# A change to a kernel

A Trainium2 kernel in raw Bass. Each change is traced through the code before it is run; then its result is given, and at the end why.

## The inputs

From the reference program:

~~~python
D_MODEL = 1024
BATCH = 1
SEQ = 512
DEPTH = 2
DEC_BATCH = 1
DEC_SEQ = 64
PAST_LEN = 256
CHUNK = 64
Q_BLOCK = 128
N_HEADS = 8
Q_LORA = 256
KV_LORA = 128
NOPE_DIM = 64
ROPE_DIM = 32
V_DIM = 64
QK_DIM = NOPE_DIM + ROPE_DIM
ATTN_W = N_HEADS * V_DIM
POOL_W = D_MODEL - ATTN_W
POOL_WINDOWS = (2, 4, 8, 16)
POOL_GROUPS = len(POOL_WINDOWS)
POOL_GC = POOL_W // POOL_GROUPS
POOL_HIST = max(POOL_WINDOWS) - 1
IN_W = Q_LORA + KV_LORA + ROPE_DIM + POOL_W
MIX_W = ATTN_W + POOL_W
D_FF = 128 * ((8 * D_MODEL // 3 + 127) // 128)
N_EXPERTS = 8
TOP_K = 2
D_EXPERT = D_FF // 2
N_DENSE = (DEPTH + 1) // 2
N_MOE = DEPTH // 2
ROPE_THETA = 10000.0
EPS = 1e-6
ATTN_SCALE = QK_DIM ** -0.5
NEG_INF = -1e30
kernel_name = 'hymba_mla_pool_stream_step'
~~~

The reference program's inputs, by name, type and shape:

~~~text
x_prompt: float32 [1, 512, 1024]
x_sample: float32 [1, 64, 1024]
c_prompt: float32 [1, 1024]
c_sample: float32 [1, 1024]
cache_ckv: float32 [2, 1, 256, 128]
cache_krope: float32 [2, 1, 256, 32]
state_pool: float32 [2, 1, 15, 512]
g_mix: float32 [2, 1024]
g_ffn: float32 [2, 1024]
w_ada: float32 [2, 1024, 6144]
b_ada: float32 [2, 6144]
w_in: float32 [2, 1024, 928]
g_q_lat: float32 [2, 256]
g_kv_lat: float32 [2, 128]
w_uq: float32 [2, 256, 768]
w_ukv: float32 [2, 128, 1024]
g_qn_nope: float32 [2, 64]
g_qn_rope: float32 [2, 32]
g_kn_nope: float32 [2, 64]
g_kn_rope: float32 [2, 32]
w_pool: float32 [2, 4, 128, 128]
pool_scale: float32 [2, 512]
w_out: float32 [2, 1024, 1024]
w_ffn_gate: float32 [1, 1024, 2816]
w_ffn_up: float32 [1, 1024, 2816]
w_ffn_down: float32 [1, 2816, 1024]
w_router: float32 [1, 1024, 8]
b_router: float32 [1, 8]
w_exp_gate: float32 [1, 8, 1024, 1408]
w_exp_up: float32 [1, 8, 1024, 1408]
w_exp_down: float32 [1, 8, 1408, 1024]
~~~

## The kernel

This version passes the check below. Parts that the changes do not touch are left out, as marked.

~~~python
from contextlib import ExitStack
import concourse.bass as bass
from concourse import mybir
ALU = mybir.AluOpType
ACT = mybir.ActivationFunctionType
F32 = mybir.dt.float32
U32 = mybir.dt.uint32
F32R = mybir.dt.float32r
AX = mybir.AxisListType
P = 128
D = 1024
KD = D // P
T_P, T_S = 512, 64
T = T_P + T_S
HALF = T // 2
DEPTH = 2
PAST = 256
CHUNK = 64
NH = 8
Q_LORA, KV_LORA = 256, 128
NOPE, ROPE, VD = 64, 32, 64
QK = NOPE + ROPE
LAT = Q_LORA + KV_LORA + ROPE
POOL_G = 4
HIST = 15
N_EXP = 8
F_EXP = 1408
KF = F_EXP // P
W_GU = (512, 512, 384)
W_DN = 512
GRP_T = 3
GRP = GRP_T * P
MAX_OVER = 2
# ... lines 34 to 39 stand in the diff
NORM_N = T // NORM_T
N_DENSE_PARTS = 2
# ... lines 42 to 44 left out
TILES = [(t * P, min(P, T - t * P)) for t in range((T + P - 1) // P)]
KEYS = T_P + PAST + T_S
KTILES = [(t * P, min(P, KEYS - t * P)) for t in range((KEYS + P - 1) // P)]
NT, NKT = len(TILES), len(KTILES)
EXT = HIST + T_P + HIST + T_S
S_AT = HIST + T_P
SLOTS = 5
SLOT = 2 * KF * P
# ... lines 53 to 59 left out
S_BUF, P_BUF = 3, 2
# ... lines 61 to 87 left out
for kind, _ in EVENTS:
# ... lines 89 to 95 left out
def build(nc, d, o):
    with ExitStack() as ctx:
        def sb(name, shape, dt=F32):
            return ctx.enter_context(nc.sbuf_tensor(name, shape, dt))
        def sem(name):
            return ctx.enter_context(nc.semaphore(name))
        PS = ctx.enter_context(nc.psum_tensor("PS", [P, 8, 512], F32))
        big = sb("big", [P, SLOTS * SLOT + KD * T])
        ring = big[:, 0:SLOTS * SLOT].rearrange("p (s n) -> p s n", s=SLOTS)
        x = sb("x", [P, KD, T])
        hT = big[:, SLOTS * SLOT:].rearrange("p (k t) -> p k t", k=KD)
# ... lines 107 to 113 left out
        ident = sb("ident", [P, P])
        ones = sb("ones", [P, P])
        eps = sb("eps", [P, 1])
        cs = sb("cs", [P, 2, NT, ROPE])
        ptab = sb("ptab", [P, POOL_G, 16])
        gmix = sb("gmix", [P, DEPTH, 2, KD])
        glat = sb("glat", [P, DEPTH, 3])
# ... lines 121 to 127 stand in the diff
        topi = sb("topi", [P, NT, 8], U32)
        topf = sb("topf", [P, NT, 8])
# ... lines 130 to 142 stand in the diff
        tab = sb("tab", [P, 16], U32)
# ... lines 144 to 152 stand in the diff
        work = msb("work", [P, NH * (T + KEYS) + NKT * 512])
# ... lines 154 to 159 stand in the diff
        uE = msb("uE", [P, POOL_G, EXT])
        win = msb("win", [P, 2, EXT])
        rstd = msb("rstd", [P, T])
# ... lines 163 to 193 left out
        hg_hi = sb("hg_hi", [P, KD, GRP], F32R)
        hg_lo = sb("hg_lo", [P, KD, GRP], F32R)
        mt_hi = sb("mt_hi", [P, KF, GRP], F32R)
        mt_lo = sb("mt_lo", [P, KF, GRP], F32R)
        expert_ring = big[:, 0:MOE_SLOTS * MOE_SLOT].rearrange("p (s n) -> p s n", s=MOE_SLOTS)
        rest = big[:, MOE_SLOTS * MOE_SLOT:]
# ... lines 200 to 206 stand in the diff
        const_in, x_in = sem("const_in"), sem("x_in")
        past_in = sem("past_in")
        out_sem = sem("stored")
        slot_full = [sem(f"slot_full{i}") for i in range(SLOTS)]
        expert_full = [sem(f"expert_full{i}") for i in range(MOE_SLOTS)]
        setup = sem("setup")
        gains_set = sem("gains_set")
        silu_c = sem("silu_c")
        ada_done, row_done, modT_done, mod_done, amod_done = sem("ada_done"), sem("row_done"), sem("modT_done"), sem("mod_done"), sem("amod_done")
        lat_in, mod_in = [sem("lat_in0"), sem("lat_in1")], sem("mod_in")
        c_in, c_cleared, wpool_in = sem("c_in"), sem("c_cleared"), sem("wpool_in")
# ... lines 218 to 220 left out
        h_prompt, h_sample = sem("h_prompt"), sem("h_sample")
# ... lines 222 to 227 left out
        v_copied = sem("v_copied")
        s_done, max_done, exp_done, pT_done, pT_copied, pv_done, o_scaled, o_T, o_copied = (
            sem("s_done"), sem("max_done"), sem("exp_done"), sem("pT_done"), sem("pT_copied"), sem("pv_done"), sem("o_scaled"),
            sem("o_T"), sem("o_copied"))
        mask_in = sem("mask_in")
        y_done, x_done = sem("y_done"), sem("x_done")
        silu_done, mid_done, acc_done = (
            sem("silu_done"), sem("mid_done"), sem("acc_done"))
        h_split_hi, h_split_lo, dw_split_hi, dw_split_lo, mid_split_hi, mid_split_lo, dense_unit = (
            sem("h_split_hi"), sem("h_split_lo"), sem("dw_split_hi"), sem("dw_split_lo"), sem("mid_split_hi"), sem("mid_split_lo"),
# ... lines 238 to 247 stand in the diff
            sem("gsilu"), sem("gmid"), sem("m_T"), sem("m_hi"), sem("m_lo"), sem("y_copied"), sem("y_stored"))
        back_in, weighed, back_T, added = [sem(f"back_in{t}") for t in range(NT)], sem("weighed"), sem("back_T"), sem("added")
        act_chain, dve_chain, pool_chain = sem("act_chain"), sem("dve_chain"), sem("pool_chain")
# ... lines 251 to 257 stand in the diff
            if u < 2 * KF:
                return u // 2, u % 2 * D, D
# ... lines 260 to 268 stand in the diff
                self.eng, self.s, self.n = eng, s, 0
            def step(self, ins):
                ins.then_inc(self.s, 1)
                self.n += 1
            def sync(self):
                self.eng.wait_ge(self.s, self.n)
        @block.sync
        def _(sp):
# ... lines 277 to 304 left out
            def store_caches(l):
# ... lines 306 to 312 left out
                sp.dma_start(o["pool"][l, :, :, 0, :], uE[:, :, S_AT - HIST:S_AT]).then_inc(out_sem, 16)
                sp.dma_start(o["pool"][l, :, :, 1, :], uE[:, :, EXT - HIST:EXT]).then_inc(out_sem, 16)
            sp.dma_start(cT[:], d["c"]).then_inc(c_in, 16)
            sp.dma_start(ident[:], d["ident"]).then_inc(c_in, 16)
            for n in range(SLOTS):
                fill_ada(n)
            for dst, src in ((bada, "b_ada"), (gmix, "g_norm")):
                sp.dma_start(dst[:], d[src]).then_inc(mod_in, 16)
            sp.dma_start(x[:], d["x"]).then_inc(x_in, 16)
            for n in range(SLOTS, 2 * ADA_PARTS):
# ... lines 323 to 330 stand in the diff
                for j in range(2):
                    sp.dma_start(grow[:, l, j, :], d["g_rope"][l, j].partition_broadcast(P)).then_inc(const_in, 16)
# ... lines 333 to 338 left out
            sp.dma_start(work[QK:QKM, 0:NH * (T + KEYS)], d["chunk_mask"]).then_inc(mask_in, 16)
# ... lines 340 to 353 left out
            sp.wait_ge(out_sem, 16 * 6)
# ... lines 355 to 357 left out
            sp.dma_start(work[QK:QKM, 0:NH * (T + KEYS)], d["chunk_mask"]).then_inc(mask_in, 16)
            sp.dma_start(wpool[:], d["w_pool"][1]).then_inc(wpool_in, 16)
            sp.wait_ge(d_done, 4)
            sp.dma_start(uE[:, :, S_AT:S_AT + HIST], d["hist"][1]).then_inc(past_in, 16)
# ... lines 362 to 370 stand in the diff
                a, w = UNIT_AT[u], UNIT_COLS[u]
                if isinstance(e, int):
                    src = d["e_w"][e, a * P:(a + w) * P].rearrange("(p n) -> p n", p=P)
                else:
# ... lines 375 to 395 stand in the diff
                with sp.If(n_over > j):
                    e = sp.value_load(tab[0:1, 10 + j:11 + j], min_val=0, max_val=N_EXP - 1)
                    for u in range(UNITS_G):
                        expert_unit(e, u, (N_EXP + j) * UNITS_G + u - MOE_SLOTS + 1)
            for u in range(2):
                expert_unit(0, u, n_over * UNITS_G + N_EXP * UNITS_G + u - MOE_SLOTS + 1)
            for t, (at, n) in enumerate(TILES):
                sp.wait_ge(added, t + 1)
                sp.dma_start(o["y"][:, :, at:at + n], x[:, :, at:at + n]).then_inc(out_sem, 16)
            sp.wait_ge(out_sem, 16 * (6 * DEPTH + NT))
        @block.tensor
        def _(pe):
# ... lines 408 to 448 left out
            def mixer(l):
                def latents(t):
# ... lines 451 to 455 left out
                    for k in range(KD):
                        kind = f"t{k // 4}"
# ... lines 458 to 616 left out
            def ffn(l):
# ... lines 618 to 631 left out
                for e in range(N_DENSE_PARTS):
                    for u in range(2 if e == 0 else 0, DENSE_UNITS):
                        g = e * DENSE_UNITS + u
                        pe.wait_ge(dw_split_lo, g + 1)
                        if u < 2 * KF:
# ... lines 637 to 639 left out
                            bank, ks, n, a_hi, a_lo = 4 * (c % 2) + 2 * w, range(KD), KD, h_hi, h_lo
                        else:
# ... lines 642 to 651 left out
                            bank, ks, n, a_hi, a_lo = 2 * (m % 4), (range(6, KF) if j else range(6)), KF, mid_hi, mid_lo
                        for h in range(2):
                            for q, k in enumerate(ks):
# ... lines 655 to 689 stand in the diff
            def group(i):
                n = pe.value_load(tab[0:1, bass.ds(i, 1)], min_val=1, max_val=GRP_T)
# ... lines 692 to 696 left out
                for u, (w, c, j) in enumerate(EXPERT_UNITS):
                    if u in PAIR_AT:
                        q = PAIR_AT[u]
                        pe.wait_ge(gmid, i * 3 + q // 2 + 1)
                        pe.wait_ge(*((m_lo, i * N_TURNS + q) if q else (g_lo, (i + 1) * GRP_T)))
                    if u in ROWS_AT:
                        if ROWS_AT[u] == 0:
                            pe.wait_ge(m_lo, (i + 1) * N_TURNS)
                        turn_group(i + 1, ROWS_AT[u])
# ... lines 706 to 711 stand in the diff
                        if j == 0:
                            pe.wait_ge(gmid if c else gsilu, i * 3 + 3)
                        if c == 0:
                            pe.wait_ge(m_lo, i * N_TURNS + 2 * j + 2)
                    rows, cols = unit_rows(u)
# ... lines 717 to 733 left out
                    for t in range(GRP_T - 1, 0, -1):
                        with pe.If(n > t):
                            body(t)
                    body(0).then_inc(unit_done, 1)
# ... lines 738 to 744 stand in the diff
                        group(r * (N_EXP // 2) + q)
                n_over = pe.value_load(tab[0:1, 12:13], min_val=0, max_val=MAX_OVER)
# ... lines 747 to 775 left out
        def _(act):
# ... lines 777 to 795 left out
            def squares(n):
                act.activation(idle[:], eps[:], ACT.Sqrt)
                for m in range(KD):
# ... lines 799 to 804 left out
                    act.activation(sqx[:, m % 2, :] if m else rstd[:], x[:, m, :], ACT.Square).then_inc(squared, 1)
                    if n == 1 and 3 <= m < 6:
# ... lines 807 to 812 stand in the diff
                    squares(n)
                act.wait_ge(ms_done, n + 1)
                act.activation(rms[:, 0, :], PS[0:NORM_T, 6, 0:NORM_N], ACT.Sqrt, bias=eps[0:NORM_T, :], scale=1.0 / D).then_inc(rms_done, 1)
                act.wait_ge(mod_done, 6 * l + 3 * which + 2)
                act.wait_ge(amod_done, n + 1)
                for k in range(KD):
                    act.wait_ge(hn_done, KD * n + k + 1)
                    act.activation(hT[:, k, 0:T_P], hT[:, k, 0:T_P], ACT.Identity, bias=mod[:, l, 24 * which + k, 0:1],
                                   scale=amod[:, l, which, k, 0:1]).then_inc(h_prompt, 1)
# ... lines 822 to 837 left out
            def mixer(l):
# ... lines 839 to 865 left out
                for j in range(QKT):
                    n = TILES[j][1] if j < NT else KTILES[j - NT][1]
                    b0 = Q_BANK[j % 2]
# ... lines 869 to 924 left out
            def heads_out(l, j):
                at, n = TILES[j] if j < NT else KTILES[j - NT]
                dst = (qT if j < NT else kT)[0:QK, :, at:at + n]
                for h in range(2):
                    act.wait_ge(qk_T, 2 * (QKT * l + j) + h + 1)
                    src = PS[0:QK, 4 + (2 * j + h) % 2, :].rearrange("p (b t) -> p b t", b=4)[:, :, 0:n]
                    act.activation(dst[:, 4 * h:4 * h + 4, :], src, ACT.Copy,
                                   scale=g96[:, l, (0 if j < NT else 1):(1 if j < NT else 2)]).then_inc(qk_copied, 1)
            def ffn(l):
                for e in range(N_DENSE_PARTS):
                    for u in range(DENSE_UNITS):
# ... lines 936 to 940 left out
                        if u < 2 * KF and u % 2 == 1:
                            c, b0 = u // 2, 4 * (u // 2 % 2)
# ... lines 943 to 947 left out
                        if 2 <= u <= 2 * KF and u % 2 == 0:
                            c = u // 2 - 1
                            act.wait_ge(mid_done, e * KF + c + 1)
                            act.copy(mid_hi[:, c, :], mid[:, c % 2, :]).then_inc(mid_split_hi, 1)
# ... lines 952 to 955 left out
            def split_unit(i, u):
                i, u = i + u // UNITS_G, u % UNITS_G
                act.wait_ge(expert_full[u % MOE_SLOTS], (i * (UNITS_G // MOE_SLOTS) + u // MOE_SLOTS + 1) * 16)
                if not isinstance(i, int) or i or u >= 3:
# ... lines 960 to 968 stand in the diff
                    with act.If(n > 1):
                        for a in after:
                            act.wait_ge(*a)
                        op(GRP_T).then_inc(s, 1)
# ... lines 973 to 976 left out
                for u in range(UNITS_G):
# ... lines 978 to 983 left out
                    if u < 12 and u % 4 == 2:
                        c = u // 4
                        cols = W_GU[c]
                        left = [[(y_stored, (i + 1) * 16)], [], [(m_T, i * N_TURNS + 2)]][c]
                        wide(lambda q: act.activation(mg[:, c % 2, 0:q, 0:cols], PS[:, 0:q, 0:cols], ACT.Silu),
                             gsilu, *left, (unit_done, i * UNITS_G + u))
                    if u == 17:
# ... lines 991 to 1009 stand in the diff
                        group(r * (N_EXP // 2) + q)
                n_over = act.value_load(tab[0:1, 12:13], min_val=0, max_val=MAX_OVER)
# ... lines 1012 to 1031 left out
        def _(dve):
# ... lines 1033 to 1100 left out
            def mixer(l):
# ... lines 1102 to 1131 left out
                for j in range(QKT):
# ... lines 1133 to 1149 left out
                    if j < NT:
                        for g in range(2):
                            src = PS[0:n, b0 + g, 0:384].rearrange("p (h c) -> p h c", h=4)
# ... lines 1153 to 1172 left out
                def copy_probs(u):
# ... lines 1174 to 1178 left out
                    src, dst = PS[:, S_BUF + u % P_BUF, :], probT[:, u % P_BUF, :]
# ... lines 1180 to 1207 left out
                for m in range(KD):
                    dve.wait_ge(y_done, KD * l + m + 1)
                    add_gated(2 * (m % 3), l, m, 16, x_done)
                    if m:
# ... lines 1212 to 1220 stand in the diff
                chain.step(dve.tensor_tensor(logit[0:T_S, 4, :], v[0:T_S, 4, :], br[0:T_S, :], ALU.add))
                chain.sync()
# ... lines 1223 to 1229 left out
                dve.tensor_tensor(tw[:, :, 0:1], top[:, :, 1:2], top[:, :, 0:1], ALU.subtract).then_inc(tw_done, 1)
                chain.sync()
                each = lambda a: a.unsqueeze(1).to_broadcast([P, NT, N_EXP])
# ... lines 1233 to 1244 stand in the diff
                chain.sync()
                big = over[:, 2, :]
# ... lines 1247 to 1282 left out
                dve.tensor_copy(tab[:, 0:14], tabf[:, 0:14]).then_inc(tab_ready, 1)
                dve.wait_ge(top_done, 1)
                chain.step(dve.tensor_scalar(tw[:, :, 2:3], tw[:, :, 1:2], 1.0, None, ALU.add))
                chain.sync()
# ... lines 1287 to 1303 stand in the diff
                def wide(op, s, *after):
                    with dve.If(n > 1):
                        for a in after:
                            dve.wait_ge(*a)
                        op(GRP_T).then_inc(s, 1)
# ... lines 1309 to 1312 left out
                for u in range(UNITS_G):
# ... lines 1314 to 1321 left out
                                                         ALU.subtract), m_lo, (m_hi, i * N_TURNS + PAIR_AT[u] + 1))
                    if u in ROWS_AT:
# ... lines 1324 to 1336 stand in the diff
                n_over = dve.value_load(tab[0:1, 12:13], min_val=0, max_val=MAX_OVER)
                with dve.If(n_over > 0):
# ... lines 1339 to 1341 left out
                for t, (at, n) in enumerate(TILES):
                    for j in range(2):
                        dve.tensor_scalar(weigh[0:n, t, j, 0:n], ident[0:n, 0:n], tw[0:n, t, 3 - j:4 - j], None, ALU.mult).then_inc(weighed, 1)
# ... lines 1345 to 1355 left out
            def ffn(l):
# ... lines 1357 to 1361 left out
                for e in range(N_DENSE_PARTS):
                    for u in range(DENSE_UNITS):
# ... lines 1364 to 1366 left out
                        if turned:
                            c, b0 = u // 2 - 1, 4 * ((u // 2 - 1) % 2)
# ... lines 1369 to 1384 left out
                dve.memset(uE[:, :, 0:HIST], 0.0).then_inc(setup, 1)
# ... lines 1386 to 1391 stand in the diff
            modulation(0)
            for m in range(KD):
                sum_squares(0, m)
            modulation(1)
            for l in range(DEPTH):
                norm(2 * l)
                if l == 0:
                    dve.wait_ge(const_in, 16 * CONSTS)
# ... lines 1400 to 1406 left out
        def _(pool):
# ... lines 1408 to 1425 left out
            def windows(l):
                pool.wait_ge(setup, l + 1)
                pool.wait_ge(past_in, 64 * (l + 1))
                for b in range(POOL_G):
# ... lines 1430 to 1432 left out
                    src = uE[:, b, :]
                    for i in range(b + 1):
                        dst = win[:, (b + b - i) % 2, :]
# ... lines 1436 to 1439 left out
                        src = dst
                    pool.tensor_tensor(src[:, HIST:HIST + 16], src[:, HIST:HIST + 16], ptab[:, b, :], ALU.mult).then_inc(win_done, 1)
            def rope_keys(l):
                for j in range(NKT):
                    n = KTILES[j][1]
                    jj = j + NT
# ... lines 1446 to 1455 stand in the diff
                    pool.wait_ge(const_in, 16 * CONSTS)
                tables(l)
# ... lines 1458 to 1482 stand in the diff
                n = gather(i + 1)
                dst = y_dst.rearrange("(g t p) n -> g p t n", t=GRP_T, p=P)[bass.ds(i, 1)].rearrange("a p t n -> (a p) t n")
                with pool.If(n > 1):
                    pool.wait_ge(y_copied, i * 2 + 4)
                    pool.dma_start(dst, yg).then_inc(y_stored, 16)
                with pool.Else():
                    pool.wait_ge(y_copied, i * 2 + 4)
                    pool.dma_start(dst[:, 0:1, :], yg[:, 0:1, :]).then_inc(y_stored, 16)
            groups = pool.value_load(tab[0:1, 13:14], min_val=N_EXP, max_val=N_EXP + MAX_OVER)
            pool.wait_ge(y_stored, (groups + 1) * 16)
# ... lines 1493 to 1499 left out
def constants():
    import numpy as np
    inv = (1.0 / (10000.0 ** (np.arange(0, ROPE, 2, dtype=np.float32) / np.float32(ROPE)))).astype(np.float32)
    pos = np.concatenate([np.arange(T_P), PAST + np.arange(T_S), np.zeros(NT * P - T)]).astype(np.float32)
    ang = (pos[:, None] * inv[None, :]).astype(np.float32).astype(np.float64)
    c, s = np.cos(ang), np.sin(ang)
    cs = np.stack([np.concatenate([c, c], 1), np.concatenate([-s, s], 1)]).astype(np.float32)
    cs = cs.reshape(2, NT, P, ROPE).transpose(2, 0, 1, 3)
    ptab = np.ones((P, POOL_G, 16), np.float32)
# ... lines 1509 to 1511 left out
    iota8 = np.tile(np.arange(N_EXP, dtype=np.float32), (P, 1))
    p = np.arange(P)
    before = (p[:, None] < p[None, :]).astype(np.float32)
    e = np.arange(N_EXP)
    econst = np.tile(np.stack([e, GRP * e, N_EXP - 1 - e]).astype(np.float32), (P, 1, 1))
    tok_id = (np.arange(NT)[None, :] * P + p[:, None]).astype(np.float32)
    chunk = np.arange(T_P) // CHUNK
    at = 2 * np.arange(MASKS)[:, None]
    mask_q, mask_k = np.zeros((MASKS, T)), np.zeros((MASKS, KEYS))
# ... lines 1521 to 1527 stand in the diff
    from concourse.bass_utils import run_bass_kernel_spmd
    a = {k: np.asarray(v) for k, v in inp.items()}
    cols = lambda v: v.reshape(-1, v.shape[-1] // P, P)
    x = np.concatenate([a["x_prompt"][0], a["x_sample"][0]], 0)
# ... lines 1532 to 1558 left out
    arrays = {
        "x": x.T.reshape(KD, P, T).transpose(1, 0, 2),
        "c": c.T.reshape(KD, P, 2).transpose(1, 0, 2),
        "ada": a["w_ada"].reshape(DEPTH, ADA_PARTS, 2, P, 6, D).transpose(0, 4, 1, 3, 2, 5).reshape(ADA_JOBS, ADA_PARTS, P, -1),
        "b_ada": cols(a["b_ada"]).transpose(2, 0, 1),
        "g_norm": np.stack([cols(a["g_mix"]), cols(a["g_ffn"])], 1).transpose(3, 0, 1, 2),
        "g_lat": np.concatenate([cols(a["g_q_lat"]), cols(a["g_kv_lat"])], 1).transpose(2, 0, 1),
# ... lines 1566 to 1572 stand in the diff
        "hist": a["state_pool"][:, 0].reshape(DEPTH, HIST, POOL_G, P).transpose(0, 3, 2, 1),
        "w_t0": w_lat[:, :, 0:4].reshape(DEPTH, P, -1),
        "w_t1": w_lat[:, :, 4:8].reshape(DEPTH, P, -1),
# ... lines 1576 to 1598 left out
~~~

## The check

Each version is built for the chip and then run in the instruction-level simulator with its race detector on. The run must end, and the outputs must be finite and agree with the reference within bounds. A version can fail by a data race, a semaphore race, a deadlock, NaN or inf, wrong values, a read of memory that it has not written, or a refusal by the build. The simulator fills memory that was never written with NaN and refuses most reads of bytes that still belong to an earlier tile.

## Change 1, to the kernel above

~~~diff
--- before.py
+++ after.py
@@ -34,6 +34,7 @@
 N_LIST = N_EXP + MAX_OVER + 1
 MOE_SLOTS = 6
 MOE_SLOT = 2048
+V_END = 2 * 3 * MOE_SLOT
 N_TURNS = (KF + 1) // 2
 DENSE_UNITS = 2 * KF + 2 * KD
 NORM_T = 96
@@ -121,7 +122,6 @@
         g96 = sb("g96", [QK, DEPTH, 2])
         grow = sb("grow", [P, DEPTH, 2, ROPE])
         pscale = sb("pscale", [P, DEPTH, POOL_G])
-        wr = sb("wr", [P, KD, N_EXP])
         br = sb("br", [P, N_EXP])
         logit = sb("logit", [P, NT, N_EXP])
         top = sb("top", [P, NT, 8])
@@ -130,13 +130,12 @@
         iota8 = sb("iota8", [P, N_EXP])
         tw = sb("tw", [P, NT, 4])
         oh = sb("oh", [P, 2, NT, N_EXP])
-        picked = sb("picked", [P, NT, N_EXP])
+        picked = sb("picked", [P, NT + 1, N_EXP])
         rank = sb("rank", [P, NT + 1, N_EXP])
         over = sb("over", [P, 6, N_EXP])
         pos_e = sb("pos_e", [P, 2, NT, N_EXP])
         pos_f = sb("pos_f", [P, 2, NT])
         pos = sb("pos", [P, 2, NT], U32)
-        lists = sb("lists", [N_LIST * GRP_T, P])
         slot_tok = sb("slot_tok", [P, N_LIST * GRP_T], U32)
         group_tok = sb("group_tok", [P, GRP_T], U32)
         tabf = sb("tabf", [P, 16])
@@ -144,9 +143,12 @@
         before = sb("before", [P, P])
         econst = sb("econst", [P, 3, N_EXP])
         tok_id = sb("tok_id", [P, NT])
+        tok_u = sb("tok_u", [P, NT], U32)
+        fold = sb("fold", [P, N_EXP])
+        iota = sb("iota", [P, P])
+        place0 = sb("place0", [P, NT])
         qtab = sb("qtab", [P, 2, NT, ROPE])
         ktab = sb("ktab", [P, 2, NT, ROPE])
-        zeros = sb("zeros", [P, D // 8])
         mixer_only = ctx.enter_context(ExitStack())
         def msb(name, shape, dt=F32):
             return mixer_only.enter_context(nc.sbuf_tensor(name, shape, dt))
@@ -154,6 +156,8 @@
         qT = work[0:QKM, 0:NH * T].rearrange("p (h t) -> p h t", h=NH)
         kT = work[0:QKM, NH * T:NH * (T + KEYS)].rearrange("p (h t) -> p h t", h=NH)
         V = work[:, NH * (T + KEYS):].rearrange("p (t n) -> p t n", t=NKT)
+        wr = work[:, V_END:V_END + KD * 32].rearrange("p (k n) -> p k n", k=KD)
+        found0 = work[:, V_END + KD * 32:V_END + KD * 32 + GRP_T * NT * P].rearrange("p (g t n) -> p g t n", g=GRP_T, t=NT)
         w_lat = work[:, NH * (T + KEYS):NH * (T + KEYS) + KD * LAT]
         qlT = msb("qlT", [P, 2, T])
         ckvT = msb("ckvT", [P, KEYS])
@@ -200,7 +204,7 @@
         mg = rest[:, 0:GRP_T * D].rearrange("p (b t n) -> p b t n", b=2, t=GRP_T)
         yg = rest[:, 0:GRP_T * D].rearrange("p (t n) -> p t n", t=GRP_T)
         hg = rest[:, GRP_T * D:2 * GRP_T * D].rearrange("p (t n) -> p t n", t=GRP_T)
-        h_rows = big[:, SLOTS * SLOT - 2 * D:SLOTS * SLOT].rearrange("p (t n) -> p t n", t=2)
+        h_rows = big[:, SLOTS * SLOT - NT * D:SLOTS * SLOT].rearrange("p (t n) -> p t n", t=NT)
         back = big[:, 2 * MOE_SLOT:2 * MOE_SLOT + 2 * NT * P + 8 * D]
         weigh = back[:, 0:2 * NT * P].rearrange("p (t k n) -> p t k n", t=NT, k=2)
         found = back[:, 2 * NT * P:].rearrange("p (t k n) -> p t k n", t=4, k=2)
@@ -238,10 +242,11 @@
             sem("dense_unit"))
         lg_done, top_done, tw_done, picked_done, rank_done, pos_done, tab_ready = (
             sem("lg_done"), sem("top_done"), sem("tw_done"), sem("picked_done"), sem("rank_done"), sem("pos_done"), sem("tab_ready"))
-        rows_T, rows_copied, scattered, list_in, list_T, list_done = (
-            sem("rows_T"), sem("rows_copied"), sem("scattered"), sem("list_in"), sem("list_T"), sem("list_done"))
-        rows_stored = [sem("rows_stored0"), sem("rows_stored1")]
-        zero_set, y_cleared = sem("zero_set"), sem("y_cleared")
+        rows_T, rows_copied, rows_stored, scattered, list_in = (
+            sem("rows_T"), sem("rows_copied"), sem("rows_stored"), sem("scattered"), sem("list_in"))
+        wr_in, lg_copied, found0_done, list0_done, tok0_done = (
+            sem("wr_in"), sem("lg_copied"), sem("found0_done"), sem("list0_done"), sem("tok0_done"))
+        zero_set, first_in = sem("zero_set"), [sem(f"first_in{t}") for t in range(GRP_T)]
         gathered, gtok_done, g_T, g_hi, g_lo = sem("gathered"), sem("gtok_done"), sem("g_T"), sem("g_hi"), sem("g_lo")
         hi_done, lo_done, unit_done = sem("hi_done"), sem("lo_done"), sem("unit_done")
         gsilu, gmid, m_T, m_hi, m_lo, y_copied, y_stored = (
@@ -251,7 +256,7 @@
         PARTS = N_DENSE_PARTS
         row_dst = nc.dram_tensor("h_rows", (T, D), F32, kind="Internal").ap()
         y_dst = nc.dram_tensor("y_slots", ((N_LIST - 1) * GRP, D), F32, kind="Internal").ap()
-        list_dst = nc.dram_tensor("slot_list", (N_LIST * GRP, 1), F32, kind="Internal").ap()
+        list_dst = nc.dram_tensor("slot_list", (N_LIST * GRP, 1), U32, kind="Internal").ap()
         def dense_buffers(g):
             return (dw3_hi, dw3_lo) if g == 2 else (dw_hi[:, g % 2, :], dw_lo[:, g % 2, :])
         def dense_half(u):
@@ -260,9 +265,10 @@
             m, j = (u - 2 * KF) // 2, u % 2
             return KF + m // 2, (m % 2) * KF * P + j * 6 * P, (KF - 6 if j else 6) * P
         ROUNDS = [0, 1, 2, 2 + N_DENSE_PARTS, 3 + N_DENSE_PARTS]
+        ROW_BANK, FIRST_BANK = (4, 2, 6, 4, 2), (4, 6, 2)
         U_BANK, Q_BANK, O_BANK, POOL_BANK = 6, (2, 0), (5, 6), (1, 2, 0, 7)
         QKT = NT + NKT
-        CONSTS = 17
+        CONSTS = 19
         block = ctx.enter_context(nc.Block())
         class Chain:
             def __init__(self, eng, s):
@@ -323,8 +329,8 @@
                 fill_ada(n)
             for q in range(2):
                 sp.dma_start(w_lat[:, 4 * LAT * q:4 * LAT * (q + 1)], d[f"w_t{q}"][0]).then_inc(lat_in[q], 16)
-            for dst, src in ((cs, "cs"), (ptab, "ptab"), (glat, "g_lat"), (pscale, "pool_scale"), (wr, "w_router"), (iota8, "iota8"),
-                             (before, "before"), (econst, "econst"), (tok_id, "tok_id")):
+            for dst, src in ((cs, "cs"), (ptab, "ptab"), (glat, "g_lat"), (pscale, "pool_scale"), (iota8, "iota8"), (before, "before"),
+                             (econst, "econst"), (tok_id, "tok_id"), (tok_u, "tok_u"), (fold, "fold"), (iota, "iota")):
                 sp.dma_start(dst[:], d[src]).then_inc(const_in, 16)
             for l in range(DEPTH):
                 sp.dma_start(g96[0:NOPE, l, :], d["g_nope"][l]).then_inc(const_in, 16)
@@ -362,9 +368,8 @@
             store_caches(1)
             for j in range(4):
                 fill(f"o{j}", 1, d["w_o"][1, j], 2 * D)
-            sp.wait_ge(zero_set, 2)
-            sp.dma_start(y_dst.rearrange("(p g) (h n) -> p (g h) n", p=P, h=8),
-                         zeros[:].unsqueeze(1).to_broadcast([P, 8 * (N_LIST - 1) * GRP_T, D // 8])).then_inc(y_cleared, 16)
+            sp.wait_ge(y_done, KD + 1)
+            sp.dma_start(wr, d["w_router"]).then_inc(wr_in, 16)
             def expert_unit(e, u, split):
                 if split is not None:
                     sp.wait_ge(lo_done, split)
@@ -375,21 +380,22 @@
                     src = d["e_w"][bass.ds(e, 1), a * P:(a + w) * P].rearrange("a (p n) -> (a p) n", p=P)
                 sp.dma_start(expert_ring[:, u % MOE_SLOTS, 0:w], src).then_inc(expert_full[u % MOE_SLOTS], 16)
             for u in range(MOE_SLOTS):
-                if u == MOE_SLOTS - 1:
+                if u == 4:
                     for t, (at, n) in enumerate(TILES):
                         sp.wait_ge(rows_copied, t + 1)
-                        sp.dma_start(row_dst[at:at + n, :], h_rows[0:n, t % 2, :]).then_inc(rows_stored[t % 2], 16)
-                    for j in range(2):
-                        sp.wait_ge(rows_stored[j], 16 * len(range(j, NT, 2)))
+                        sp.dma_start(row_dst[at:at + n, :], h_rows[0:n, t, :]).then_inc(rows_stored, 16)
+                    sp.wait_ge(rows_stored, 16 * NT)
                 for s_ in range(u * MOE_SLOT // SLOT, ((u + 1) * MOE_SLOT - 1) // SLOT + 1):
                     sp.wait_ge(*released(*[(k, n) for k, n, r in CHUNKS if r == s_][-1]))
                 expert_unit(0, u, None)
-            sp.wait_ge(scattered, 16 * 2 * NT)
-            sp.dma_start(lists[:], list_dst.rearrange("(g p) o -> g (p o)", p=P)).then_inc(list_in, 16)
             for e in range(N_EXP):
                 for u in range(UNITS_G):
                     if e or u >= MOE_SLOTS:
                         expert_unit(e, u, e * UNITS_G + u - MOE_SLOTS + 1)
+                    if e == 0 and u == 9:
+                        sp.wait_ge(scattered, 16 * 2 * NT)
+                        sp.dma_start(slot_tok[:], list_dst.rearrange("(g p) o -> p (g o)", p=P),
+                                     allow_slow_non_contiguous=True).then_inc(list_in, 16)
             sp.wait_ge(tab_ready, 1)
             n_over = sp.value_load(tab[0:1, 12:13], min_val=0, max_val=MAX_OVER)
             for j in range(MAX_OVER):
@@ -655,35 +661,59 @@
                                 mm = products(g, bank, h, q, k, a_hi, a_lo, n)
                         mm.then_inc(dense_unit, 1)
             def turn_rows():
-                pe.wait_ge(h_prompt, KD * (2 * DEPTH))
-                pe.wait_ge(h_sample, KD * (2 * DEPTH))
+                def turn_row(t, k):
+                    at, n = TILES[t]
+                    b = ROW_BANK[t]
+                    return pe.transpose(PS[0:n, b + k // 4, (k % 4) * P:(k % 4 + 1) * P], hT[:, k, at:at + n], ident[:])
+                def row_tile(t):
+                    if t >= 3:
+                        pe.wait_ge(rows_copied, t - 2)
+                    for k in range(KD):
+                        mm = turn_row(t, k)
+                    mm.then_inc(rows_T, 1)
+                def list_tile(g):
+                    pe.wait_ge(found0_done, g + 1)
+                    if g == 2:
+                        pe.wait_ge(tok0_done, 1)
+                    for t in range(NT):
+                        mm = pe.matmul(PS[:, g % 2, 0:1], found0[:, g, t, :], tok_id[:, t:t + 1], start=(t == 0), stop=(t == NT - 1))
+                    mm.then_inc(list0_done, 1)
+                pe.wait_ge(wr_in, 16)
+                for k in range(KD):
+                    pe.wait_ge(h_prompt, KD * (2 * DEPTH - 1) + k + 1)
+                    pe.wait_ge(h_sample, KD * (2 * DEPTH - 1) + k + 1)
+                    c = 32 * (k % 4)
+                    for h in range(2):
+                        mm = pe.matmul(PS[c:c + 32, h, 0:HALF], wr[:, k, :], hT[:, k, h * HALF:(h + 1) * HALF], start=(k < 4), stop=(k >= 4))
+                    if k == KD - 1:
+                        mm.then_inc(lg_done, 1)
+                    for t in range(2):
+                        mm = turn_row(t, k)
+                        if k == KD - 1:
+                            mm.then_inc(rows_T, 1)
+                pe.wait_ge(lg_copied, 2)
                 for t, (at, n) in enumerate(TILES):
-                    for k in range(KD):
-                        mm = pe.matmul(PS[0:n, 0, t * N_EXP:(t + 1) * N_EXP], hT[:, k, at:at + n], wr[:, k, :],
-                                       start=(k == 0), stop=(k == KD - 1))
+                    mm = pe.matmul(PS[0:n, 0, t * N_EXP:(t + 1) * N_EXP], rstd[:, at:at + n], fold[:], start=True, stop=True)
                 mm.then_inc(lg_done, 1)
-                for t, (at, n) in enumerate(TILES):
-                    if t >= 2:
-                        pe.wait_ge(rows_copied, t - 1)
-                    for k in range(KD):
-                        mm = pe.transpose(PS[0:n, 2 + 2 * (t % 2) + k // 4, (k % 4) * P:(k % 4 + 1) * P], hT[:, k, at:at + n], ident[:])
-                    mm.then_inc(rows_T, 1)
+                row_tile(2)
                 pe.wait_ge(picked_done, 1)
-                for t in range(NT):
-                    cols = PS[:, 1, t * N_EXP:(t + 1) * N_EXP]
-                    mm = pe.matmul(cols, before[:], picked[:, t, :], start=True, stop=(t == 0))
-                    for q in range(t):
-                        mm = pe.matmul(cols, ones[:], picked[:, q, :], start=False, stop=(q == t - 1))
-                for t in range(NT):
-                    mm = pe.matmul(PS[:, 1, NT * N_EXP:(NT + 1) * N_EXP], ones[:], picked[:, t, :], start=(t == 0), stop=(t == NT - 1))
+                flat = picked[:].rearrange("p t e -> p (t e)")
+                for q in range(NT + 1):
+                    mm = pe.matmul(PS[:, 1, q * N_EXP:(NT + 1) * N_EXP], ones[:] if q else before[:], flat[:, 0:(NT + 1 - q) * N_EXP],
+                                   start=(q == 0), stop=(q == NT))
                 mm.then_inc(rank_done, 1)
-                pe.wait_ge(list_in, 16)
-                nl = N_LIST * GRP_T
-                pe.transpose(PS[:, 1, 128:128 + nl], lists[:], ident[0:nl, 0:nl]).then_inc(list_T, 1)
+                row_tile(3)
+                row_tile(4)
+                for g in range(GRP_T):
+                    list_tile(g)
+            def turn_first(t):
+                pe.wait_ge(first_in[t], 16)
+                for k in range(KD):
+                    mm = pe.transpose(PS[:, FIRST_BANK[t] + k // 4, (k % 4) * P:(k % 4 + 1) * P], hg[:, t, k * P:(k + 1) * P], ident[:])
+                mm.then_inc(g_T, 1)
             def turn_group(i, t):
-                pe.wait_ge(gathered, (i + 1) * 16 * GRP_T)
-                if t or not isinstance(i, int) or i:
-                    pe.wait_ge(g_lo, i * GRP_T + t)
+                pe.wait_ge(gathered, i * 16 * GRP_T)
+                pe.wait_ge(g_lo, i * GRP_T + t)
                 for k in range(KD):
                     mm = pe.transpose(PS[:, 6 + k // 4, (k % 4) * P:(k % 4 + 1) * P], hg[:, t, k * P:(k + 1) * P], ident[:])
                 mm.then_inc(g_T, 1)
@@ -706,6 +736,8 @@
                     pe.wait_ge(lo_done, i * UNITS_G + u + 1)
                     if w == "g" and j == 0:
                         pe.wait_ge(*((gsilu, i * 3 + c) if c else (y_copied, i * 2 + 1)))
+                    if u == 2:
+                        pe.wait_ge(g_lo, (i + 1) * GRP_T)
                     if w == "u" and j == 0:
                         pe.wait_ge(*((gmid, i * 3 + c) if c else (y_copied, i * 2 + 2)))
                     if w == "d":
@@ -738,7 +770,7 @@
             def experts():
                 turn_rows()
                 for t in range(GRP_T):
-                    turn_group(0, t)
+                    turn_first(t)
                 pe.wait_ge(tab_ready, 1)
                 with pe.Fori(0, 2) as r:
                     for q in range(N_EXP // 2):
@@ -807,6 +839,8 @@
                         if m == 3:
                             act.wait_ge(out_sem, 16 * 6)
                         split_dense(m - 3)
+                    if n == 3 and m >= 6:
+                        split_unit(0, m - 6)
             def norm(n):
                 l, which = n // 2, n % 2
                 if which == 1:
@@ -960,9 +994,9 @@
                     act.wait_ge(unit_done, i * UNITS_G + u - 2)
                 w = UNIT_COLS[u]
                 act.copy(w_hi[:, u % 3, 0:w], expert_ring[:, u % MOE_SLOTS, 0:w]).then_inc(hi_done, 1)
-            def turned_group(i, t):
+            def turned_group(i, t, bank=6):
                 act.wait_ge(g_T, i * GRP_T + t + 1)
-                act.copy(hg_hi[:, :, t * P:(t + 1) * P], PS[:, 6:8, :].rearrange("p b (k t) -> p (b k) t", k=4)).then_inc(g_hi, 1)
+                act.copy(hg_hi[:, :, t * P:(t + 1) * P], PS[:, bank:bank + 2, :].rearrange("p b (k t) -> p (b k) t", k=4)).then_inc(g_hi, 1)
             def group(i):
                 n = act.value_load(tab[0:1, bass.ds(i, 1)], min_val=1, max_val=GRP_T)
                 def wide(op, s, *after):
@@ -991,19 +1025,17 @@
                         for c in range(2):
                             wide(lambda q: act.copy(yg[:, 0:q, c * W_DN:(c + 1) * W_DN], PS[:, 3 * c:3 * c + q, :]), y_copied, (unit_done, i * UNITS_G + 17 + c))
             def experts():
-                for u in range(2):
-                    split_unit(0, u)
+                act.wait_ge(lg_done, 1)
+                act.copy(rstd[:, 0:HALF], PS[:, 0, 0:HALF]).then_inc(lg_copied, 1)
                 for t, (at, n) in enumerate(TILES):
                     act.wait_ge(rows_T, t + 1)
-                    if t >= 2:
-                        act.wait_ge(rows_stored[t % 2], 16 * (t // 2))
-                    b0 = 2 + 2 * (t % 2)
-                    act.copy(h_rows[0:n, t % 2, :].rearrange("p (b n) -> p b n", b=2), PS[0:n, b0:b0 + 2, :]).then_inc(rows_copied, 1)
-                    if t == 2:
-                        act.wait_ge(tw_done, 1)
-                        act.activation(tw[:, :, 1:2], tw[:, :, 0:1], ACT.Exp).then_inc(top_done, 1)
+                    b0 = ROW_BANK[t]
+                    act.copy(h_rows[0:n, t, :].rearrange("p (b n) -> p b n", b=2), PS[0:n, b0:b0 + 2, :]).then_inc(rows_copied, 1)
+                act.wait_ge(tw_done, 1)
+                act.activation(tw[:, :, 1:2], tw[:, :, 0:1], ACT.Exp).then_inc(top_done, 1)
+                act.wait_ge(out_sem, 16 * 6 * DEPTH)
                 for t in range(GRP_T):
-                    turned_group(0, t)
+                    turned_group(0, t, FIRST_BANK[t])
                 act.wait_ge(tab_ready, 1)
                 with act.Fori(0, 2) as r:
                     for q in range(N_EXP // 2):
@@ -1212,9 +1244,13 @@
                         sum_squares(2 * l + 1, m - 1)
                     if l == 0 and 4 <= m < 7:
                         split_dense(m - 4)
+                    if l == 1 and m == KD - 1:
+                        split_unit(0, 0)
                 sum_squares(2 * l + 1, KD - 1)
             def route():
                 dve.wait_ge(lg_done, 1)
+                dve.tensor_copy(rstd[:, HALF:T], PS[:, 1, 0:HALF]).then_inc(lg_copied, 1)
+                dve.wait_ge(lg_done, 2)
                 v = PS[:, 0, 0:NT * N_EXP].rearrange("p (t e) -> p t e", t=NT)
                 brb = br[:].unsqueeze(1).to_broadcast([P, 4, N_EXP])
                 chain.step(dve.tensor_tensor(logit[:, 0:4, :], v[:, 0:4, :], brb, ALU.add))
@@ -1233,12 +1269,22 @@
                 for k in range(2):
                     chain.step(dve.tensor_tensor(oh[:, k], topf[:, :, k:k + 1].to_broadcast([P, NT, N_EXP]), each(iota8[:]), ALU.is_equal))
                 chain.sync()
-                chain.step(dve.tensor_tensor(picked[:], oh[:, 0], oh[:, 1], ALU.add))
+                chain.step(dve.tensor_tensor(picked[:, 0:NT, :], oh[:, 0], oh[:, 1], ALU.add))
                 chain.sync()
                 dve.memset(picked[T_S:P, NT - 1, :], 0.0).then_inc(picked_done, 1)
                 dve.wait_ge(rank_done, 1)
                 chain.step(dve.tensor_copy(rank[:].rearrange("p t e -> p (t e)"), PS[:, 1, 0:(NT + 1) * N_EXP]))
                 chain.sync()
+                chain.step(dve.scalar_tensor_tensor(out=place0[:], in0=rank[:, 0:NT, 0], scalar=1.0, in1=picked[:, 0:NT, 0], op0=ALU.add, op1=ALU.mult))
+                chain.sync()
+                def first_token(g):
+                    dve.wait_ge(list0_done, g + 1)
+                    dve.tensor_copy(group_tok[:, g:g + 1], PS[:, g % 2, 0:1]).then_inc(tok0_done, 1)
+                for g in range(GRP_T):
+                    dve.scalar_tensor_tensor(out=found0[:, g], in0=place0[:].unsqueeze(2).to_broadcast([P, NT, P]), scalar=-float(g * P),
+                                             in1=iota[:].unsqueeze(1).to_broadcast([P, NT, P]), op0=ALU.add, op1=ALU.is_equal).then_inc(found0_done, 1)
+                for g in range(GRP_T):
+                    first_token(g)
                 cnt = rank[:, NT, :]
                 for j in range(4):
                     chain.step(dve.tensor_scalar(over[:, j, :], cnt, float((j + 1) * P), None, ALU.is_gt))
@@ -1287,17 +1333,15 @@
                 chain.step(dve.reciprocal(tw[:, :, 3:4], tw[:, :, 2:3]))
                 chain.sync()
                 chain.step(dve.tensor_tensor(tw[:, :, 2:3], tw[:, :, 1:2], tw[:, :, 3:4], ALU.mult))
-                dve.wait_ge(list_T, 1)
-                dve.tensor_copy(slot_tok[:], PS[:, 1, 128:128 + N_LIST * GRP_T]).then_inc(list_done, 1)
             def split_unit(i, u):
                 i, u = i + u // UNITS_G, u % UNITS_G
                 dve.wait_ge(hi_done, i * UNITS_G + u + 1)
                 w = UNIT_COLS[u]
                 dve.tensor_tensor(w_lo[:, u % 3, 0:w], expert_ring[:, u % MOE_SLOTS, 0:w], w_hi[:, u % 3, 0:w].bitcast(F32),
                                   ALU.subtract).then_inc(lo_done, 1)
-            def turned_group(i, t):
+            def turned_group(i, t, bank=6):
                 dve.wait_ge(g_hi, i * GRP_T + t + 1)
-                dve.tensor_tensor(hg_lo[:, :, t * P:(t + 1) * P], PS[:, 6:8, :].rearrange("p b (k t) -> p (b k) t", k=4),
+                dve.tensor_tensor(hg_lo[:, :, t * P:(t + 1) * P], PS[:, bank:bank + 2, :].rearrange("p b (k t) -> p (b k) t", k=4),
                                   hg_hi[:, :, t * P:(t + 1) * P].bitcast(F32), ALU.subtract).then_inc(g_lo, 1)
             def group(i):
                 n = dve.value_load(tab[0:1, bass.ds(i, 1)], min_val=1, max_val=GRP_T)
@@ -1324,13 +1368,13 @@
                         turned_group(i + 1, ROWS_AT[u])
                     split_unit(i, u + 2)
             def experts():
-                for u in range(2):
-                    split_unit(0, u)
+                split_unit(0, 1)
                 route()
+                dve.wait_ge(out_sem, 16 * 6 * DEPTH)
                 dve.memset(tabf[:, 14:16], 0.0).then_inc(y_copied, 2)
                 dve.wait_ge(tab_ready, 1)
                 for t in range(GRP_T):
-                    turned_group(0, t)
+                    turned_group(0, t, FIRST_BANK[t])
                 with dve.Fori(0, 2) as r:
                     for q in range(N_EXP // 2):
                         group(r * (N_EXP // 2) + q)
@@ -1386,6 +1430,7 @@
             dve.memset(scT[:], 0.0).then_inc(c_cleared, 1)
             dve.memset(ones[:], 1.0).then_inc(acc_done, 1)
             dve.memset(logit[:], 0.0).then_inc(dense_unit, 2)
+            dve.memset(picked[:, NT, :], 0.0)
             dve.memset(uE[:, :, 0:HIST], 0.0)
             dve.memset(eps[:], EPS).then_inc(setup, 1)
             dve.wait_ge(mod_in, 32)
@@ -1446,10 +1491,9 @@
                     pool.wait_ge(qk_T, 2 * (QKT * l + jj - 1))
                     rows = tok[0:n, jj % 2, :].rearrange("p (h c) -> p h c", h=NH)
                     pool.tensor_copy(rows[:, :, NOPE:QK], kr[0:n, j:j + 1, :].to_broadcast([n, NH, ROPE])).then_inc(krc_done, 1)
-            pool.memset(zeros[:], 0.0).then_inc(zero_set, 1)
-            pool.memset(lists[:], 0.0).then_inc(zero_set, 1)
-            pool.wait_ge(zero_set, 2)
-            pool.dma_start(list_dst.rearrange("(g p) o -> g (p o)", p=P), lists[:]).then_inc(y_stored, 16)
+            pool.memset(slot_tok[:], 0).then_inc(zero_set, 1)
+            pool.wait_ge(zero_set, 1)
+            pool.dma_start(list_dst.rearrange("(p g) o -> p (g o)", p=P), slot_tok[:]).then_inc(y_stored, 16)
             for l in range(DEPTH):
                 norm(2 * l)
                 if l == 0:
@@ -1458,25 +1502,25 @@
                 rope_keys(l)
                 windows(l)
                 norm(2 * l + 1)
-            pool.wait_ge(y_cleared, 16)
+            pool.wait_ge(rows_T, NT)
+            pool.wait_ge(rows_stored, 16 * NT)
+            for t in range(GRP_T):
+                pool.wait_ge(tok0_done, t + 1)
+                pool.indirect_dma_start(hg[:, t, :], None, row_dst, bass.IndirectOffsetOnAxis(group_tok[:, t:t + 1], 0)).then_inc(first_in[t], 16)
             pool.wait_ge(y_stored, 16)
             pool.wait_ge(pos_done, 1)
             for k in range(2):
                 for t, (at, n) in enumerate(TILES):
-                    pool.indirect_dma_start(list_dst, bass.IndirectOffsetOnAxis(pos[0:n, k, t:t + 1], 0), tok_id[0:n, t:t + 1],
+                    pool.indirect_dma_start(list_dst, bass.IndirectOffsetOnAxis(pos[0:n, k, t:t + 1], 0), tok_u[0:n, t:t + 1],
                                             None).then_inc(scattered, 16)
             def gather(i):
                 pool.tensor_copy(group_tok[:], slot_tok[:, bass.ds(i * GRP_T, GRP_T)]).then_inc(gtok_done, 1)
-                pool.wait_ge(gtok_done, i + 1)
-                n = None if isinstance(i, int) else pool.value_load(tab[0:1, bass.ds(i - 1, 1)], min_val=1, max_val=GRP_T)
+                pool.wait_ge(gtok_done, i)
+                n = pool.value_load(tab[0:1, bass.ds(i - 1, 1)], min_val=1, max_val=GRP_T)
                 for t in range(GRP_T):
                     pool.indirect_dma_start(hg[:, t, :], None, row_dst, bass.IndirectOffsetOnAxis(group_tok[:, t:t + 1], 0)).then_inc(gathered, 16)
                 return n
-            pool.wait_ge(list_done, 1)
-            for j in range(2):
-                pool.wait_ge(rows_stored[j], 16 * len(range(j, NT, 2)))
-            pool.wait_ge(rows_T, NT)
-            gather(0)
+            pool.wait_ge(list_in, 16)
             pool.wait_ge(tab_ready, 1)
             with pool.Fori(0, pool.value_load(tab[0:1, 13:14], min_val=N_EXP, max_val=N_EXP + MAX_OVER)) as i:
                 pool.wait_ge(g_T, (i + 1) * GRP_T)
@@ -1521,7 +1565,7 @@
     mask_q[:, :T_P] = chunk == at
     mask_k[:, :T_P] = np.where(chunk == at + 1, NEG, 0.0)
     mask = np.concatenate([np.tile(mask_q, NH), np.tile(mask_k, NH)], 1).astype(np.float32)
-    return {"chunk_mask": mask, "before": before, "econst": econst, "tok_id": tok_id, "ident": np.eye(P, dtype=np.float32), "cs": np.ascontiguousarray(cs), "ptab": ptab, "iota8": iota8}
+    return {"chunk_mask": mask, "before": before, "econst": econst, "tok_id": tok_id, "tok_u": tok_id.astype(np.uint32), "fold": (p[:, None] % 32 == e[None, :]).astype(np.float32), "iota": np.tile(p[None, :] + 1.0, (P, 1)).astype(np.float32), "ident": np.eye(P, dtype=np.float32), "cs": np.ascontiguousarray(cs), "ptab": ptab, "iota8": iota8}
 def kernel(**inp):
     import numpy as np
     import concourse.bacc as bacc
@@ -1566,7 +1610,7 @@
         "g_nope": np.stack([a["g_qn_nope"], a["g_kn_nope"]], -1),
         "g_rope": np.stack([a["g_qn_rope"], a["g_kn_rope"]], 1),
         "pool_scale": cols(a["pool_scale"]).transpose(2, 0, 1),
-        "w_router": a["w_router"][0].reshape(KD, P, N_EXP).transpose(1, 0, 2),
+        "w_router": np.pad(a["w_router"][0].reshape(KD, P, N_EXP).transpose(1, 0, 2), ((0, 0), (0, 0), (0, 32 - N_EXP))),
         "b_router": a["b_router"][0],
         "krope": a["cache_krope"].reshape(DEPTH, 2, P, ROPE),
         "ckv": a["cache_ckv"][:, 0].transpose(0, 2, 1),
~~~

### Trace

1. Hunks, in order.
 - Constants: `V_END` = 12288.
 - SBUF: `wr`, `lists`, `zeros` leave. `picked` grows to NT+1. `tok_u`, `fold`, `iota`, `place0` arrive. `wr` (8×32) and `found0` (3×5×128) become views of `work`. `h_rows` has five tiles.
 - Semaphores: single `rows_stored`; new `wr_in`, `lg_copied`, `found0_done`, `list0_done`, `tok0_done`, `first_in[3]`; `list_T`, `list_done`, `y_cleared` leave. `list_dst` is U32. `ROW_BANK`, `FIRST_BANK`, CONSTS 19.
 - SP: constant loads, `wr` load, rows stored before unit 4, slot list loaded after unit 9, no clear of `y_dst`.
 - PE: router in column tiles, fold, flat rank, `list_tile`, `turn_first`, wait at u == 2.
 - ACT/DVE: units 0 and 1 split earlier, rstd copies, first list, `bank` argument.
 - Pool: memset of `slot_tok`, first gathers, scatter of `tok_u`, gather without group 0.
 - Host: padded router, new constants.

2. Space and extents. Persistent floats per partition: 64+128+128 leave and 8+5+8+128+5 arrive, so the footprint shrinks. `work` holds 8·(576+832)+7·512 = 14848 columns. `wr` is 12288..12544 and `found0` 12544..14464, inside it.

3. Constant count. The load loop had 9 entries and now has 11: cs, ptab, glat, pscale, iota8, before, econst, tok_id, tok_u, fold, iota. 17+2 = 19 matches `CONSTS = 19`. Is `tok_u` declared U32 in DRAM? The host writes `tok_id.astype(np.uint32)`, but the declaration lines are left out. A float declaration would ask SP for a casting DMA, which the Trainium skill (DMA page) gives only to GpSimd. No printed line shows that.

4. `wr` load. SP waits `y_done, KD + 1`, the first output product of layer 1. PE completes matmuls in order, so the attention reads of V are past, as are the `w_lat` reads. The mask load ends at column 11264. PE waits `wr_in, 16`. The padded source fills all 32 columns.

5. Early splits. ACT does `split_unit(0, m - 6)` at m = 6, 7 of norm 3; DVE does unit 0 at m == 7 and unit 1 in `experts`. Could this be a cycle? Unit 0 needs ring slot 0 released, at latest by the y products. DVE has already done `add_gated` for m = 7 before its wait on hi_done 1. ACT at m = 6 needs no x tile past the seventh. PE's y products are not held by either split, so no cycle appears. The name `V_END` = 2·3·2048 places `w_hi` and `w_lo` over the qT/kT columns. The home of the attention output still read by y m = 7 is left out, so it remains unseen.

6. Router. For k = 0..3, `start` clears bank 0/1 × one quadrant each; k = 4..7 return to the same quadrant and add. The PSUM page gives the zero region as bank × written quadrants, so the starts do not clear each other. Output starts 0/32/64/96 with M = 32 are legal column tiles, and N = 288 fits a bank. `lg_done` rises once, on k = 7, h = 1, last in order. The interleaved transposes use banks 4,5 and 2,3. y used banks 0..5, all read before x_done and hence before norm 3 gives `h_prompt`.

7. Does `rstd` get overwritten too early? ACT and DVE write it after `lg_done` 1, which follows all eight h counts, so the matmuls of `rms_sum` have read it. ACT reads bank 0 and DVE bank 1, so the banks differ. PE waits `lg_copied, 2`, then folds `rstd` against `p % 32 == e`: each expert gets its four quadrant sums, while rows 8..31 meet a zero column. DVE waits `lg_done, 2` before reading bank 0.

8. Rank. q = 0 writes 0:48 with `before`; q = 1 writes 8:48 with ones × flat[0:40]; q = 5 writes 40:48 with flat[0:8]. Block t gets `before·picked_t` plus tiles 0..t-1; block 5 gets zero from the memset tail plus all five tiles. That equals the old ranks and counts. The tail memset sits early in the DVE stream, before its `picked_done`.

9. First list. place0 = (rank+1)·picked; a place of 130 at g = 1 becomes 2 and matches iota[1], slot 129. Unpicked rows give 0, -128 or -256, never 1..128. The product with `tok_id` gives integers up to 575, exact. Banks: g = 0 uses bank 0 after the logits were read; g = 1 uses bank 1, after `rank` was copied, since found0 depends on it; g = 2 reuses bank 0 after `tok0_done, 1`. The copy converts to U32.

10. Row tiles. Banks are (4,2,6,4,2). t = 3 waits rows_copied 1 and t = 4 waits 2, each the former holder. `h_rows` spans 8960..14080; unit 3 ends at 8192, and unit 4 waits `rows_stored, 16 * NT`. The threshold is the full sum, so shared counts are sound.

11. First gathers write `hg` at 15360..18432, over hT. Pool waits `rows_T` 5, after the router products too, and rows_stored 80. Each gather has its own semaphore, which the DMA page asks for. `turn_first` uses banks 4, 6, 2; the last row copies from these precede rows_stored. `hg_hi`/`hg_lo` may cover `found0`, `wr`, `uE`: g_T follows all list products on PE, and both engines wait `out_sem, 16 * 6 * DEPTH`.

12. Banks 2..5 against group 0. Unit 2 waits `g_lo, (i + 1) * GRP_T`, which frees banks 3..5. Does unit 0 write bank 2 before DVE reads tile 2? Writing bank 2 takes n > 2, and the tile 2 products need its lo half; the wait lies in left-out lines. With n = 2, ACT's `wide` silu reads bank 2 after unit_done 2, possibly unordered with DVE's subtract. Both are reads, DVE starts its read as soon as g_hi 3 comes, and two full units lie between. A narrow concern rather than a demonstrated failure.

13. Lists. Pool zeroes `slot_tok`, stores it, waits y_stored 16, and scatters `tok_u`. SP waits scattered 160 after unit 9, then reloads `slot_tok`. Unit 9 needs lo_done 4; scattering needs only route and first gathers, so no cycle. Each engine issues 8·33 = 264 element descriptors plus completion, far under 65,535. Pool waits `list_in`. The first loop trip calls gather(1): gtok_done ≥ 1, then gathered reaches 48, and PE asks `i * 16 * GRP_T` = 48. `group_tok` is rewritten only after g_T 3, which implies the first gathers landed.

14. Uncleared `y_dst`: n = 1 stores one tile, n > 1 stores three, and positions fall below the stored count. No printed line reads an unstored slot.

15. The order, indices and counts that can be checked close. The riskiest new access is the gather into `hg` over hT, closed by `pool.wait_ge(rows_T, NT)`. What remains is the unseen dtype of `tok_u`, the unseen home of the attention output, and the bank 2 overlap. The forecast is a pass.

Verdict before the run: it passes the check (chance of passing: 72 in 100).

### Result

The version failed with a data race.

~~~text
PsumBankConflict: PSUM bank conflict (core 0): Activation READ(PS) and the earlier DVE READ(PS) both use PSUM bank 2, partitions 0-31, and nothing orders them: the earlier instruction is DVE instruction #851 and engine Activation is only synchronized with DVE instructions through #850.
Prior Instruction I-16979 : DVE TensorTensor wait:S[g_hi]>=3 out=[dt.float32r@hg_lo_set+256:[[3072, 128], [384, 8], [1, 128]]] in=[dt.float32@PS_set+1024:[[4096, 128], [1, 1024]], dt.float32@hg_hi_set+256:[[3072, 128], [384, 8], [1, 128]]] op=AluOpType.subtract  update:S[g_lo]++1
Current Instruction I-13894 : ACT Activation wait:S[unit_done]>=R[Activation_tmp_13882] out=[dt.float32@big_set+12288:[[18688, 128], [1, 1536]]] in=[dt.float32@PS_set:[[4096, 128], [1, 1536]], 0, 1, 0] func=ActivationFunctionType.Silu  update:S[gsilu]++1
~~~

## Trying a fix

Step 12 found it: DVE #851, waiting g_hi 3 and raising g_lo, is `turned_group(0, 2, 2)`; the ACT Silu of group 0 reads banks 0 to 2 after `unit_done` 2. The g_lo wait at `u == 2` follows both counted units, so it orders nothing before that read.

~~~diff
--- before.py
+++ after.py
@@ -737,5 +737,5 @@
                     if w == "g" and j == 0:
                         pe.wait_ge(*((gsilu, i * 3 + c) if c else (y_copied, i * 2 + 1)))
-                    if u == 2:
+                    if u == 0:
                         pe.wait_ge(g_lo, (i + 1) * GRP_T)
                     if w == "u" and j == 0:
~~~

With the wait before unit 0, `unit_done` 2 implies g_lo 3, so the Silu follows the subtract; bank 2 writes and unit 2 stay covered. DVE turns group 0 before entering `group`, and later groups' turns come in the group before theirs, so no cycle appears. No count or space changes. A second race, behind this first report, is the main risk; a pass is likelier. Chance of passing: 80 in 100.

The patched version passed the check.

The pass confirms that waiting for g_lo 3 before unit 0 closes the reported pair; the patched version was not run on a chip. The patch cures the fault but adds more order than needed: at n = 1 or 2, units 0 and 1 of group 0 now wait for the splits of tiles that they do not use. At n = 3 unit 0 needs all three splits anyway. The waits for single tiles stand in left-out lines. A g_lo wait in the `left` entry of ACT's first silu would order the read alone; it was not tried. The forecast on later groups' turns guesses at the left-out `ROWS_AT`.

## Why change 1 failed

The PSUM page decides the case: an ACT read and a DVE read of one bank and quadrant conflict too. In the earlier passing kernel these tiles used banks 6 and 7, outside the silu's three banks. On a chip an overlap would raise `PSUM_COLLISION` and corrupt reads. Two units of matmuls lie between, but nothing in the failing version forbids the overlap.

The trace in hindsight. Step 12 found the exact pair and then dismissed it: "Both are reads, DVE starts its read as soon as g_hi 3 comes, and two full units lie between." Two reads are no excuse, and elapsed time is not an order. DVE also need not start its read as soon as g_hi 3 comes: its `experts` first finishes `route`, waits for `tab_ready` and subtracts tiles 0 and 1, while ACT copies all three tiles before its own wait for `tab_ready`. The printed lines were enough: `wide` calls `op(GRP_T)` for any n > 1, and the new wait stands too late for the two units that `unit_done` 2 counts. Step 15 then listed the missing order as a remainder instead of making it the finding.

Step 14 passed the uncleared `y_dst` because no printed line reads an unstored slot. The patched version passed without the clear, which speaks for this run's inputs only.

To carry over. When a PSUM tile is moved to other banks, list every access by another engine to the same banks and 32-partition quadrants, including full-width reads of tiles not computed. Require a semaphore chain between the two accesses, even where both only read.
